# A change to a kernel

A Trainium2 kernel in raw Bass. Each change is traced through the code before it is run; then its result is given, and at the end why.

## The inputs

From the reference program:

~~~python
D_MODEL = 1024
BATCH = 1
SEQ = 512
DEPTH = 1
CHUNK = 64
QBLOCK = 128
A_HEADS = 8
A_HEAD_DIM = 64
A_WIDTH = A_HEADS * A_HEAD_DIM
KV_RANK = 128
IDX_HEADS = 8
IDX_DIM = 64
IDX_TOPK_MAX = 256
IDX_W_SCALE = (IDX_HEADS ** -0.5) * (IDX_DIM ** -0.5)
ATTN_SCALE = A_HEAD_DIM ** -0.5
NUM_BUCKETS = 32
MAX_DISTANCE = 128
B_HEADS = 4
B_KEY_DIM = 128
B_VAL_DIM = 128
B_WIDTH = B_HEADS * B_VAL_DIM
B_FDIM = B_HEADS * B_KEY_DIM
COL_AQ = A_WIDTH
COL_CKV = KV_RANK
COL_IQ = IDX_HEADS * IDX_DIM
COL_IK = IDX_DIM
COL_IW = IDX_HEADS
COL_HQ = B_FDIM
COL_HF = B_FDIM
COL_HI = B_WIDTH
COL_HG = B_WIDTH
IN_WIDTH = COL_AQ + COL_CKV + COL_IQ + COL_IK + COL_IW + COL_HQ + COL_HF + COL_HI + COL_HG
N_EXPERTS = 64
TOP_K = 8
N_GROUPS = 8
TOPK_GROUPS = 4
EXPERT_DIM = 256
SHARED_DIM = 256
ROUTED_SCALE = 2.5
MOE_BLOCK = 512
DEEPNORM_ALPHA = (2 * DEPTH) ** 0.25
DEEPNORM_BETA = (8 * DEPTH) ** -0.25
kernel_name = "hybrid_dsa_hgrn2_moe_deepnorm_adaln"
def setup_inputs(seed: int = 0) -> dict:
    key = jax.random.key(seed)
    ks = jax.random.split(key, 26)
    L, D = DEPTH, D_MODEL
    nrm = jax.random.normal
    f32 = jnp.float32
    return {
        "x": nrm(ks[0], (BATCH, SEQ, D), f32),
        "c": nrm(ks[1], (BATCH, D), f32),
        "w_ada": nrm(ks[2], (L, D, 6 * D), f32) * (0.1 * D ** -0.5),
        "b_ada": nrm(ks[3], (L, 6 * D), f32) * 0.02,
        "w_in": nrm(ks[4], (L, D, IN_WIDTH), f32) * D ** -0.5,
        "kv_norm_g": 1.0 + 0.02 * nrm(ks[5], (L, KV_RANK), f32),
        "w_uk": nrm(ks[6], (L, A_HEADS, A_HEAD_DIM, KV_RANK), f32) * KV_RANK ** -0.5,
        "w_uv": nrm(ks[7], (L, A_HEADS, KV_RANK, A_HEAD_DIM), f32) * (DEEPNORM_BETA * KV_RANK ** -0.5),
        "rel_bias": nrm(ks[8], (NUM_BUCKETS, A_HEADS), f32) * 0.5,
        "hgrn_lb": nrm(ks[9], (L, B_FDIM), f32),
        "gnorm_g": 1.0 + 0.02 * nrm(ks[10], (L, B_VAL_DIM), f32),
        "w_out": nrm(ks[11], (L, D, D), f32) * (DEEPNORM_BETA * D ** -0.5),
        "ln1_g": 1.0 + 0.02 * nrm(ks[12], (L, D), f32),
        "ln1_b": 0.02 * nrm(ks[13], (L, D), f32),
        "w_router": nrm(ks[14], (L, D, N_EXPERTS), f32) * D ** -0.5,
        "router_bias": 0.01 * nrm(ks[15], (L, N_EXPERTS), f32),
        "w_gate": nrm(ks[16], (L, N_EXPERTS, D, EXPERT_DIM), f32) * D ** -0.5,
        "w_up": nrm(ks[17], (L, N_EXPERTS, D, EXPERT_DIM), f32) * D ** -0.5,
        "w_down": nrm(ks[18], (L, N_EXPERTS, EXPERT_DIM, D), f32) * (DEEPNORM_BETA * EXPERT_DIM ** -0.5),
        "ws_gate": nrm(ks[19], (L, D, SHARED_DIM), f32) * D ** -0.5,
        "ws_up": nrm(ks[20], (L, D, SHARED_DIM), f32) * D ** -0.5,
        "ws_down": nrm(ks[21], (L, SHARED_DIM, D), f32) * (DEEPNORM_BETA * SHARED_DIM ** -0.5),
        "ln2_g": 1.0 + 0.02 * nrm(ks[22], (L, D), f32),
        "ln2_b": 0.02 * nrm(ks[23], (L, D), f32),
    }
def setup_inputs(seed=0):
    import zlib
    import numpy as np
    out = dict(_drawn_inputs(seed))
    spreads = {}
    factors = {'kv_norm_g': 5.013, 'gnorm_g': 2.901, 'ln2_g': 2.823, 'ln2_b': 2.909}
    for name, (base, spread) in spreads.items():
        noise = np.random.default_rng([zlib.crc32(name.encode()), seed]).standard_normal(out[name].shape)
        drawn = base * np.exp(spread * noise) if base else spread * noise
        out[name] = __import__('jax').numpy.asarray(drawn.astype(out[name].dtype))
    for name, factor in factors.items():
        out[name] = (out[name] * factor).astype(out[name].dtype)
    return out
~~~

## The kernel

This version passes the check below. Parts that the changes do not touch are left out, as marked.

~~~python
from contextlib import ExitStack
import concourse.bass as bass
import numpy as np
from concourse import mybir
F32 = mybir.dt.float32
BF16 = mybir.dt.bfloat16
F32R = mybir.dt.float32r
I32 = mybir.dt.int32
ALU = mybir.AluOpType
ACT = mybir.ActivationFunctionType
AX_X = mybir.AxisListType.X
P = 128
T, D = 512, 1024
NT = T // P
KD = D // P
# ... lines 16 to 18 left out
NE, ED, NG, TG, EK = 64, 256, 8, 4, 8
KF = ED // P
# ... lines 21 to 24 left out
NEG = -1.0e30
FILL = -3.0e38
TAKEN = -3.4e38
RING = 4
W = 512
NBIAS = 640
# ... lines 31 to 36 stand in the diff
    out = [(s // (2 * m) == t // (2 * m)) & (s % (2 * m) < m) & (t % (2 * m) >= m) for m in LEVELS]
    return np.stack(out + [s == t], 1).astype(np.uint8).reshape(P, -1)
def bucket_onehot():
    starts = [8, 12, 16, 23, 32, 46, 64, 91]
    out = np.zeros((32, NBIAS), np.float32)
    for m in range(NBIAS):
# ... lines 43 to 51 left out
def build(nc, x, c, w_ada, b_ada, w_in, kv_norm_g, w_uk, w_uv, rel_bias, hgrn_lb, gnorm_g, w_out,
          ln1_g, ln1_b, w_router, router_bias, w_gate, w_up, w_down, ws_gate, ws_up, ws_down,
          ln2_g, ln2_b, out):
# ... lines 55 to 65 left out
    u2_d = nc.dram_tensor("u2_rows", (T, D), F32).ap()
    y_d = nc.dram_tensor("expert_rows", (T * EK + P, D), F32).ap()
    with ExitStack() as ctx:
        def sb(name, shape, dt=F32, at=ctx):
            return at.enter_context(nc.sbuf_tensor(name, shape, dt))
        def sem(name):
            return ctx.enter_context(nc.semaphore(name))
        ps = [ctx.enter_context(nc.psum_tensor(f"ps{i}", [P, 512], F32)) for i in range(8)]
# ... lines 74 to 77 left out
        onesb = sb("onesb", [P, P], BF16)
        trib = sb("trib", [P, P], BF16)
        slot_row = sb("slot_row", [P, P])
        tok = sb("tok", [P, NT, 2], BF16)
        fk = sb("fk", [P, 2, HB * T])
        with ExitStack() as over:
# ... lines 84 to 89 stand in the diff
        stat = sb("stat", [P, 64])
        kT, qT = fk[:, 0, :], fk[:, 1, :]
        x1 = fk[:].rearrange("p a (b d) -> p (a b) d", d=D)
        mods = vg[:].rearrange("p t a n -> p (t a n)").rearrange("p (m d) -> p m d", d=D)
        lnrow = aqT[:].rearrange("p a t -> p (a t)").rearrange("p (m d) -> p m d", d=D)
        trunk = ctx.enter_context(ExitStack())
# ... lines 96 to 99 left out
        big1 = sb("big1", [P, 4, 1024], at=trunk)
# ... lines 101 to 121 left out
        vg4, fk4, ring1, ring2, ring3 = [a.rearrange("p j n -> p (j n)").rearrange("p (j n) -> p j n", n=D)
# ... lines 123 to 133 left out
        ke_tok = uT[:, 0:4, :]
        state = ya
        q_lat = uT
        biasT = big2[:].rearrange("p a (b n) -> p (a b) n", n=512)
        PT = big1[:].rearrange("p a (h n) -> p a h n", n=P)
        yaT = iqT
# ... lines 140 to 153 stand in the diff
        sel1 = sb("sel1", [P, 2, NT, P], BF16)
        gates = sb("gates", [P, NT, NE])
        akey = sb("akey", [P, NT, NE])
        posr = sb("posr", [P, NT, MAXPASS * NE + 8])
        idx = sb("idx", [P, 4], I32)
        low = sb("low", [P, 2])
# ... lines 160 to 162 left out
        rt = sb("rt", [P, 6, NT * NE])
        grp = sb("grp", [P, NT * 8 * 12])
        maskb = sb("maskb", [P, NT, NE], BF16)
        nit = sb("nit", [1, 2], I32)
        SHARED = 1
        u2T = wx[:].rearrange("p u a n -> p (u a n)")[:, RING * KD * W:(RING + 1) * KD * W].rearrange("p (b n) -> p b n", n=T)
# ... lines 169 to 237 left out
        ln_loaded = sem("ln_loaded")
# ... lines 239 to 241 left out
        x1_ready = sem("x1_ready")
# ... lines 243 to 245 left out
        v_seq = sem("v_seq")
        a_seq = sem("a_seq")
        p_seq = sem("p_seq")
        class Steps:
            def __init__(self, eng, own):
                self.eng, self.own, self.n = eng, own, 0
# ... lines 252 to 254 left out
            def wait(self):
                self.eng.wait_ge(self.own, self.n)
        units = [("ada", [(0, 0, 4)]), ("ada", [(0, 4, 8)]), ("ada", [(D, 0, 4)]), ("ada", [(D, 4, 6), (D, 6, 8)])]
# ... lines 258 to 262 left out
        for n, (kind, parts) in enumerate(units):
            filled[n % RING] += 16 * (1 if kind == "ada" else len(parts))
            full_at.append(filled[n % RING])
# ... lines 266 to 270 left out
        def unit_full(eng, n):
            eng.wait_ge(ring_full[n % RING], full_at[n])
        def unit_free(eng, n):
            if units[n][0] == "ada":
                eng.wait_ge(ada_used, used_before[n][0])
            else:
                eng.wait_ge(z_done, used_before[n][1])
# ... lines 278 to 283 left out
        def normalise(dve, step, r, dst, t):
# ... lines 285 to 295 left out
            step(dve.tensor_scalar(r, r, stat[:, 16:17], stat[:, 34:35], ALU.subtract, ALU.mult))
            step.wait()
        NB = UNROLL * 6
# ... lines 299 to 306 left out
        route_ready = sem("route_ready")
        tri8_ready = sem("tri8_ready")
        gu_done = sem("gu_done")
        silu_ready = sem("silu_ready")
        h_ready = sem("h_ready")
# ... lines 312 to 316 left out
        y2_done = sem("y2_done")
# ... lines 318 to 324 left out
        low_ready = sem("low_ready")
        idx_ready = sem("idx_ready")
        xg_zero = sem("xg_zero")
        gathered = [sem(f"gathered{i}") for i in range(2)]
        xt2_done = sem("xt2_done")
# ... lines 330 to 335 stand in the diff
        yg_summed = sem("yg_summed")
        diag_ready = sem("diag_ready")
        tile_taken = sem("tile_taken")
        scale_ready = sem("scale_ready")
        normed = sem("normed")
        row_out = sem("row_out")
        last_out = sem("last_out")
        out_stored = sem("out_stored")
        tri8 = sb("tri8", [P, 64])
        cnt = sb("cnt", [P, MAXPASS, NE])
        base = sb("base", [P, MAXPASS, NE])
# ... lines 347 to 353 stand in the diff
        wu_v = w_up[0].rearrange("e (p j) n -> e p (j n)", j=KD)
        wd_v = w_down[0].rearrange("e (p j) n -> e p (j n)", j=KF)
        VIRT = NT
        def slot_weights(s):
# ... lines 358 to 369 stand in the diff
                j = KD if src.shape[0] == D else KF
                sp.dma_start(dst, src.rearrange("(p j) n -> p (j n)", j=j)).then_inc(shared_loaded, 16)
            def load(s, e, parts=range(3)):
# ... lines 373 to 388 stand in the diff
            for b_ in range(2):
                sp.wait_ge(gathered[b_], 16)
            load(1, 1, (0, 1))
            load(2, 2, (2,))
            load(3, 3, (0,))
            sp.wait_ge(y2_done, VIRT)
            load(1, 1, (2,))
            n_steps = steps(sp)
# ... lines 397 to 401 left out
            def first_row(col):
                return sp.value_load(base_i[0:1, bass.ds(col, 1)], min_val=0, max_val=T * EK)
            n16 = sp.snap(n_steps * 16)
            with sp.Fori(0, n_steps - UNROLL, UNROLL) as i:
                i16 = sp.snap(i * 16)
                for u in range(UNROLL):
                    done = sp.snap(i + (VIRT + u + 1))
                    stored = sp.snap(i16 + (u + 4) * 16)
                    row = first_row(i + u)
                    e = sp.snap((i + (UNROLL + u)) % NE)
                    sp.wait_ge(gu_done, done)
                    load(u, e, (0, 1))
                    sp.wait_ge(y2_done, done)
                    load(u, e, (2,))
                    store(u, row, done, stored)
            for u in range(UNROLL):
                done = sp.snap(n_steps + (VIRT + u + 1 - UNROLL))
                row = first_row(n_steps + (u - UNROLL))
# ... lines 420 to 425 stand in the diff
                else:
                    sp.wait_ge(last_out, 1)
                sp.dma_start(out_t[:, t, :], x1[:, t, :]).then_inc(out_stored, 16)
            sp.wait_ge(out_stored, 16 * NT)
        def pool_tail(pool):
# ... lines 431 to 438 left out
            pool.memset(posr[:, :, MAXPASS * NE:], -1.0e6).then_inc(xg_zero, 1)
# ... lines 440 to 451 left out
            n_steps = steps(pool)
            last, zero = pool.alloc_register("last_row"), pool.alloc_register("row_zero")
            pool.reg_mov(zero, 0)
            def expert(i, u):
                pool.wait_ge(idx_ready, i + (u + 3))
                pool.reg_add(last, zero, T - 1)
                gather((u + 2) % 4, u % 2, last)
            for u in range(UNROLL):
                expert(0, u)
                pool.wait_ge(y2_left, VIRT)
                pool.wait_ge(y2_right, VIRT)
# ... lines 463 to 465 left out
                pool.tensor_tensor(acc[:, u, :], acc[:, u, :], x1[:, u, :], ALU.add).then_inc(sum_ready, 1)
            with pool.Fori(UNROLL, n_steps, UNROLL) as i:
                for u in range(UNROLL):
                    expert(i, u)
            pool.wait_ge(y_stored, 16 * n_steps + 64)
# ... lines 471 to 477 stand in the diff
                    t, k = (m - NB) // EK, (m - NB) % EK
                    if k < ON_DVE:
                        pool.wait_ge(yg_added, t + 1)
                    else:
                        pool.wait_ge(yg_summed, ON_PE * t + (k - ON_DVE) // 2 * 2 + 2)
                pool.indirect_dma_start(out=yg[:, m % NB, :], out_offset=None, in_=y_d[0:T * EK, :],
                                        in_offset=bass.IndirectOffsetOnAxis(ap=slot8i[:, m:m + 1], axis=0),
                                        bounds_check=last, oob_is_err=False).then_inc(yg_loaded[m % NB // 2], 16)
# ... lines 486 to 491 stand in the diff
                act.wait_ge(gu_done, n + 1)
                if not isinstance(n, int) or n >= 2:
                    act.wait_ge(ht_done, n - 1)
                act.activation(hs[:, u % 2, :], ps[u % 2][:, 0:ED], ACT.Silu).then_inc(silu_ready, 1)
            def turned(n, u):
                act.wait_ge(ht_done, n + 1)
                if not isinstance(n, int) or n >= 2:
                    act.wait_ge(y2_done, n - 1)
                act.activation(hT_hi[:, u % 2, :, :], ps[4][:, 0:ED].rearrange("p (j n) -> p j n", n=P),
                               ACT.Copy).then_inc(ht_ready, 1)
            def shared_out(t):
                act.wait_ge(y2_done, t + 1)
                act.wait_ge(u2_stored[0], 32)
                act.wait_ge(u2_stored[1], 32)
                act.activation(acc[:, t, 0:512], ps[6][:], ACT.Copy).then_inc(y2_left, 1)
                act.activation(acc[:, t, 512:1024], ps[7][:], ACT.Copy).then_inc(y2_right, 1)
            silu_gate(0, 0)
            silu_gate(1, 1)
            turned(0, 0)
# ... lines 511 to 540 stand in the diff
                        act.wait_ge(yg_summed, d - DIAGS + 1)
                    g = t * EK + ON_DVE + d % ON_PE
                    act.activation(diag[:, d % DIAGS, :], ident[:], ACT.Copy, scale=gate8[:, g:g + 1]).then_inc(diag_ready, 1)
            act.wait_ge(gu_done, n_steps + VIRT)
            act.wait_ge(xt2_dve, n_steps + 1)
            act.wait_ge(xt2_act, n_steps + 1)
# ... lines 547 to 557 left out
                                   bias=stat[:, 16 * t + 13:16 * t + 14]).then_inc(normed, 1)
        def pe_tail(pe, turn_u2, router):
            def gate_up(n, u, s, lhs):
                if not isinstance(n, int) or n >= 2:
                    pe.wait_ge(h_ready, n - 1)
                for k, w in enumerate(slot_weights(s)[0:2]):
# ... lines 564 to 569 stand in the diff
                if not isinstance(n, int) or n >= 1:
                    pe.wait_ge(ht_lo_ready, n)
                for j in range(KF):
                    mm = pe.transpose(ps[4][:, j * P:(j + 1) * P], hs[:, u % 2, j::KF], ident[:])
                mm.then_inc(ht_done, 1)
            def down(n, u, s, weights):
                pe.wait_ge(ht_lo_ready, n + 1)
                pe.wait_ge(wd_ready, weights)
                if not isinstance(n, int) or n >= 1:
                    pe.wait_ge(y2_left, n)
                    pe.wait_ge(y2_right, n)
                hi, lo = (w[:].rearrange("p (j n) -> p j n", j=KF) for w in (wd_hi, wd_lo[s]))
                passes = [(a, w, j) for j in range(KF) for a, w in ((hT_hi, hi), (hT_hi, lo), (hT_lo, hi))]
                for half in range(2):
                    for k, (a, w, j) in enumerate(passes):
                        mm = pe.matmul(ps[6 + half][:], a[:, u % 2, j, :], w[:, j, half * 512:half * 512 + 512],
                                       start=(k == 0), stop=(k == len(passes) - 1))
                mm.then_inc(y2_done, 1)
            def places():
                pe.wait_ge(mask_ready, 1)
                for t in range(NT):
                    for q in range(t):
                        pe.matmul(ps[2][:, t * NE:(t + 1) * NE], onesb[:], maskb[:, q, :], start=(q == 0), stop=False)
                    pe.matmul(ps[2][:, t * NE:(t + 1) * NE], trib[:], maskb[:, t, :], start=(t == 0), stop=True)
                for t in range(NT):
                    mm = pe.matmul(ps[3][:, 0:NE], onesb[:], maskb[:, t, :], start=(t == 0), stop=(t == NT - 1))
                mm.then_inc(pos_done, 1)
            def tokens_of(n, k):
                pe.wait_ge(hot_ready, n + 1)
                if not isinstance(n, int) or n >= 1:
# ... lines 600 to 603 left out
            def turn_rows(buf):
# ... lines 605 to 607 left out
                mm.then_inc(xt2_done, 1)
            def shared_gate_up(t, first=0, last=2 * KD):
                if first == 0 and t >= 2:
                    pe.wait_ge(h_ready, t - 1)
                for m in range(first, last):
                    k, j = m // KD, m % KD
                    mm = pe.matmul(ps[t % 2][:, k * ED:(k + 1) * ED], u2T[:, j, t * P:(t + 1) * P],
                                   slot_weights(SHARED)[k][:, j, :], start=(j == 0), stop=(j == KD - 1))
                if last == 2 * KD:
                    mm.then_inc(gu_done, 1)
# ... lines 618 to 633 left out
            turn_h(2, 2)
            down(2, 2, SHARED, 1)
            pe.wait_ge(gathered[0], 16)
            turn_rows(0)
            turn_h(3, 3)
            down(3, 3, SHARED, 1)
# ... lines 640 to 649 stand in the diff
                    down(i + (VIRT + u - 1), u - 1, (u - 1) % UNROLL, i + (u + 1))
                turn_h(i + (VIRT + u), u)
            for u in range(UNROLL):
                expert(0, u)
            with pe.Fori(UNROLL, n_steps, UNROLL) as i:
                for u in range(UNROLL):
                    expert(i, u)
            down(n_steps + (VIRT - 1), UNROLL - 1, UNROLL - 1, n_steps + 1)
            pe.wait_ge(xt2_act, n_steps + 1)
            pe.wait_ge(xt2_dve, n_steps + 1)
            for t in range(NT):
                if t >= 2:
                    pe.wait_ge(tile_taken, t - 1)
                for k in range(ON_DVE, EK):
# ... lines 664 to 666 left out
                    for half in range(2):
                        mm = pe.matmul(ps[2 * (t % 2) + half][:], diag[:, d % DIAGS, :],
                                       yg[:, m % NB, half * 512:half * 512 + 512], start=(k == ON_DVE), stop=(k == EK - 1))
                    mm.then_inc(yg_summed, 1)
        def dve_tail(dve, step):
# ... lines 672 to 674 left out
                step(ins)
                step.wait()
            def gate_times_up(n, u):
                dve.wait_ge(silu_ready, n + 1)
                dve.tensor_tensor(hs[:, u % 2, :], hs[:, u % 2, :], ps[u % 2][:, ED:2 * ED], ALU.mult).then_inc(h_ready, 1)
            def weights_low(s, n):
# ... lines 681 to 686 stand in the diff
                                  hT_hi[:, u % 2, :, :].bitcast(F32), ALU.subtract).then_inc(ht_lo_ready, 1)
            weights_low(SHARED, 1)
            dve.wait_ge(rout_exp, 1)
            dve.wait_ge(tri8_ready, 2)
            seq(dve.tensor_scalar(sc, sc, 1.0, None, ALU.add))
            seq(dve.reciprocal(sc, sc))
            seq(dve.tensor_tensor(sel.rearrange("p (t e) -> p t e", e=NE), sc.rearrange("p (t e) -> p t e", e=NE),
                                  rbias[:].unsqueeze(1).broadcast_to([P, NT, NE]), ALU.add))
            for g in range(G):
                step(dve.max(grp[:, 8 * g:8 * g + 8], sel[:, 8 * g:8 * g + 8]))
            step.wait()
            seq(dve.tensor_tensor(gs[:, 0:G], grp[:, 0:8 * G:8], grp[:, 1:8 * G:8], ALU.add))
            gate_times_up(0, 0)
            g4 = gs[:, 0:G].rearrange("p (t g) -> p t g", g=NG)
            other = g4.unsqueeze(2).broadcast_to([P, NT, NG, NG])
            this = g4.unsqueeze(3).broadcast_to([P, NT, NG, NG])
# ... lines 703 to 705 left out
            seq(dve.tensor_tensor(tmp2.rearrange("p (t n) -> p t n", n=NG * NG), tmp2.rearrange("p (t n) -> p t n", n=NG * NG),
                                  tri8[:].unsqueeze(1).broadcast_to([P, NT, NG * NG]), ALU.mult))
            seq(dve.tensor_tensor(tmp, tmp, tmp2, ALU.add))
            seq(dve.tensor_reduce(gs[:, G:2 * G], tmp.rearrange("p (g h) -> p g h", h=NG), AX_X, ALU.add))
            seq(dve.tensor_scalar(gs[:, 2 * G:3 * G], gs[:, G:2 * G], float(TG), None, ALU.is_lt))
            seq(dve.tensor_scalar(gs[:, 3 * G:4 * G], gs[:, 2 * G:3 * G], -1.0, -FILL, ALU.add, ALU.mult))
            grouped = lambda a: a.rearrange("p (g e) -> p g e", e=8)
            seq(dve.tensor_tensor(grouped(sel), grouped(sel), gs[:, 2 * G:3 * G].unsqueeze(2).broadcast_to([P, G, 8]), ALU.mult))
            seq(dve.tensor_tensor(grouped(sel), grouped(sel), gs[:, 3 * G:4 * G].unsqueeze(2).broadcast_to([P, G, 8]), ALU.add))
            for t in range(NT):
                step(dve.max(grp[:, 8 * t:8 * t + 8], sel[:, t * NE:(t + 1) * NE]))
            step.wait()
            for t in range(NT):
                step(dve.match_replace(sel[:, t * NE:(t + 1) * NE], grp[:, 8 * t:8 * t + 8], sel[:, t * NE:(t + 1) * NE], TAKEN))
# ... lines 720 to 722 left out
            turned_low(0, 0)
# ... lines 724 to 726 left out
            e_rows = lambda a: a.unsqueeze(1).broadcast_to([P, NT, NE])
            by_e = lambda a: a.rearrange("p (t e) -> p t e", e=NE)
            SHIFT = 1.0e6
            def shifted_places():
                dve.wait_ge(pos_done, 1)
                dve.wait_ge(xg_zero, 3)
                seq(dve.scalar_tensor_tensor(out=tmp2, in0=m_, scalar=SHIFT, in1=ps[2][:, 0:NT * NE], op0=ALU.mult, op1=ALU.add))
                seq(dve.tensor_scalar(posr[:, :, 0:NE], by_e(tmp2), -SHIFT, None, ALU.add))
            def counts():
                for r in range(MAXPASS):
                    step(dve.tensor_scalar(cnt[:, r, :], ps[3][:, 0:NE], float(-P * r), 0.0, ALU.add, ALU.max))
                seq(dve.tensor_reduce(grp[0:1, 40:41], ps[3][0:1, 0:NE], AX_X, ALU.max))
            def passes():
                for r in range(1, MAXPASS):
                    step(dve.tensor_scalar(posr[:, :, r * NE:(r + 1) * NE], by_e(tmp2), -SHIFT - P * r, None, ALU.add))
                seq(dve.tensor_scalar(cnt[:], cnt[:], float(P), None, ALU.min))
                seq(dve.tensor_copy(grow[:], ones[:, 0:1].broadcast_to([P, MAXPASS * NE])))
                seq(dve.tensor_tensor_scan(flat(base), grow[:], flat(cnt), 0.0, ALU.mult, ALU.add))
                seq(dve.tensor_tensor(flat(base), flat(base), flat(cnt), ALU.subtract))
                seq(dve.tensor_copy(base_i[:], base[0:1].rearrange("p r e -> p (r e)")))
                seq(dve.tensor_scalar(grp[0:1, 41:42], grp[0:1, 40:41], float(P), None, ALU.is_gt))
# ... lines 748 to 754 stand in the diff
                seq(dve.reciprocal(grp[:, 36:40], grp[:, 32:36]))
                seq(dve.scalar_tensor_tensor(out=gates[:], in0=gates[:], scalar=ROUTED_SCALE,
                                             in1=grp[:, 36:40].unsqueeze(2).broadcast_to([P, NT, NE]), op0=ALU.mult, op1=ALU.mult))
            def slot_keys():
                seq(dve.scalar_tensor_tensor(out=by_e(tmp), in0=by_e(tmp2), scalar=1.0 - SHIFT, in1=e_rows(base[:, 0, :]),
                                             op0=ALU.add, op1=ALU.add))
                for r in range(1, MAXPASS):
                    seq(dve.tensor_tensor(cnt[:, 0, :], base[:, r, :], base[:, r - 1, :], ALU.subtract))
                    seq(dve.tensor_scalar(cnt[:, 0, :], cnt[:, 0, :], float(-P), None, ALU.add))
# ... lines 764 to 767 left out
            def output_slots(tiles):
                for t in tiles:
                    seq(dve.max(slot8[:, t, :], akey[:, t, :]))
                    seq(dve.tensor_scalar(slot8i[:, t * EK:(t + 1) * EK], slot8[:, t, :], -1.0, None, ALU.add))
                    hit = rt[:, 4:6, :].rearrange("p a n -> p (a n)").rearrange("p (k e) -> p k e", e=NE)
                    seq(dve.tensor_tensor(hit, akey[:, t, :].unsqueeze(1).broadcast_to([P, EK, NE]),
                                          slot8[:, t, :].unsqueeze(2).broadcast_to([P, EK, NE]), ALU.is_equal))
                    seq(dve.tensor_tensor(hit, hit, gates[:, t, :].unsqueeze(1).broadcast_to([P, EK, NE]), ALU.mult))
                    seq(dve.tensor_reduce(gate8[:, t * EK:(t + 1) * EK], hit, AX_X, ALU.add))
            def one_hots(n, col, k):
                if not isinstance(n, int) or n >= 2:
                    dve.wait_ge(idx_done, n - 1)
                dve.tensor_tensor(sel1[:, k % 2, :, :], slot_row[:].unsqueeze(1).broadcast_to([P, NT, P]),
                                  col.broadcast_to([P, NT, P]), ALU.is_equal).then_inc(hot_ready, 1)
            def indices(n, k):
                dve.wait_ge(idx_done, n + 1)
                dve.tensor_scalar(low[:, k % 2:k % 2 + 1], ps[5][:, 1:2], float(OOB), None, ALU.add).then_inc(low_ready, 1)
# ... lines 785 to 788 left out
            one_hots(1, posr[:, :, 1:2], 1)
            counts()
            indices(0, 0)
            turned_low(1, 1)
            indices(1, 1)
# ... lines 794 to 805 stand in the diff
                dve.wait_ge(y2_done, i + (VIRT + u + 1))
# ... lines 807 to 830 stand in the diff
                dve.wait_ge(r_std, NT + t + 1)
                seq(dve.reciprocal(st[:, 14:15], st[:, 15:16]))
                dve.scalar_tensor_tensor(out=st[:, 13:14], in0=st[:, 12:13], scalar=-1.0, in1=st[:, 14:15],
                                         op0=ALU.mult, op1=ALU.mult).then_inc(scale_ready, 1)
            dve.wait_ge(sum_ready, NT)
            dve.wait_ge(ln_loaded, 64)
            for t in range(NT):
# ... lines 838 to 859 left out
                if t >= 1:
                    dve.wait_ge(normed, t)
                    seq(dve.tensor_tensor(acc[:, t - 1, :], acc[:, t - 1, :], lnrow[:, 0, :], ALU.mult))
                    dve.tensor_tensor(x1[:, t - 1, :], acc[:, t - 1, :], lnrow[:, 1, :], ALU.add).then_inc(row_out, 1)
# ... lines 864 to 866 left out
            seq(dve.tensor_tensor(r, r, lnrow[:, 0, :], ALU.mult))
            dve.tensor_tensor(x1[:, NT - 1, :], r, lnrow[:, 1, :], ALU.add).then_inc(last_out, 1)
        block = ctx.enter_context(nc.Block())
        @block.sync
        def _(sp):
            def load_unit(n):
# ... lines 873 to 875 left out
                if kind == "ada":
                    slot = ring[:, n % RING, :, :].rearrange("p j n -> p (j n)").rearrange("p (j n) -> p j n", n=D)
                    for k, (col, j0, j1) in enumerate(parts):
                        sp.dma_start(slot[:, j0 % 4:j0 % 4 + j1 - j0, :], ada_v[:, j0:j1, col:col + D])\
# ... lines 880 to 884 left out
            def load_rows(k):
                sp.dma_start(row_buf[k], ada_v[:, 4 * (k % 2):4 * (k % 2) + 4, (2 + k // 2) * D:(3 + k // 2) * D])\
# ... lines 887 to 912 left out
            sp.dma_start(vbias_d, vb.unsqueeze(1).broadcast_to([HA, P, NBIAS])).then_inc(vb_stored, 16)
# ... lines 914 to 948 left out
        def _(act):
# ... lines 950 to 957 left out
            small_load(bcol[:], b_ada[0, 0:2 * D].rearrange("(m p j) -> p m j", m=2, j=KD))
            act.wait_ge(ring_full[1], 16)
            small_load(kvg[:], kv_norm_g[0:1, :].broadcast_to([P, R]))
            small_load(gng[:], gnorm_g[0:1, :].broadcast_to([P, DK]))
# ... lines 962 to 965 left out
            small_load(rbias[:], router_bias[0:1, :].broadcast_to([P, NE]))
# ... lines 967 to 974 left out
            def evac(dst, func=ACT.Identity, src=None, scale=1.0):
                n = zc[0]
                act.wait_ge(z_done, n + 1)
                act.activation(dst, ps[n % 4][:] if src is None else src(ps[n % 4]), func, scale=scale).then_inc(z_evac, 1)
# ... lines 979 to 982 left out
            for t in range(NT):
                act.wait_ge(z_done, zc[0] + 1)
                act.activation(iw[:, t, :], ps[zc[0] % 4][:, 0:8], ACT.Copy, scale=IDX_SCALE)
# ... lines 986 to 996 left out
            act.activation(vb[:, 0:512], ps[5][0:HA, :], ACT.Copy)
            act.activation(vb[:, 512:NBIAS], ps[6][0:HA, 0:128], ACT.Copy).then_inc(vb_ready, 1)
# ... lines 999 to 1024 left out
            for n, dst in enumerate(rest):
# ... lines 1026 to 1031 left out
                if n == 2:
                    act.wait_ge(ct_done, 1)
                    act.activation(cT[:], ps[4][:], ACT.Copy).then_inc(ct_ready, 1)
# ... lines 1035 to 1037 left out
            for c_ in range(NT - 1):
                act.wait_ge(ket_done, c_ + 1)
                act.activation(ke_tok[:, c_, :], ps[c_][:], ACT.Copy).then_inc(ket_ready, 1)
# ... lines 1041 to 1047 left out
            def latent_query(i):
# ... lines 1049 to 1052 left out
                act.activation(q_lat[:, h, :], ps[2 + i % 2][:], ACT.Copy, scale=ATTN_SCALE).then_inc(ql_ready, 1)
            def features(c_):
# ... lines 1055 to 1057 left out
                act.activation(ybT[:, :, c_ * P:(c_ + 1) * P], ps[c_ % 2][:].rearrange("p (h n) -> p h n", n=P),
                               ACT.Copy).then_inc(ybt_ready, 1)
# ... lines 1060 to 1073 left out
            for m in range(3):
                act.dma_start(mods[:, m, :], mods_d[2 * m:2 * m + 2, :].rearrange("u n -> (u n)").unsqueeze(0).broadcast_to([P, D]))\
                    .then_inc(mods_loaded, 16)
            act.dma_start(mods[:, 3, :], b_ada[0:1, 5 * D:6 * D].broadcast_to([P, D])).then_inc(mods_loaded, 16)
# ... lines 1078 to 1080 left out
            act.dma_start(lnrow[:, 0, :], ln1_g[0:1, :].broadcast_to([P, D])).then_inc(ln_loaded, 16)
            act.dma_start(lnrow[:, 1, :], ln1_b[0:1, :].broadcast_to([P, D])).then_inc(ln_loaded, 16)
            for s in range(NSTEP):
# ... lines 1084 to 1093 left out
                if 0 <= s - 1 < NT * HA:
# ... lines 1095 to 1099 left out
                    act.activation(PT[:, 0:b + 1, h, :],
                                   ps[2 + n % 2][:, 0:P * (b + 1)].rearrange("p (k n) -> p k n", n=P),
                                   ACT.Copy).then_inc(pt_ready, 1)
                if s >= 2 and (s - 2) % 4 == 3 and s - 2 < NT * HA:
# ... lines 1104 to 1107 left out
                    act.activation(oT[:, g % 2, :], ps[4 + g % 2][:], ACT.Copy).then_inc(ot_ready, 1)
                if s >= 4 and (s - 4) % 8 == 7 and s - 4 < NT * HA:
                    b = (s - 4) // 8
                    act.wait_ge(yat_done, b + 1)
                    act.activation(yaT[:, :, b * P:(b + 1) * P], ps[7][:].rearrange("p (k n) -> p k n", n=P),
                                   ACT.Copy).then_inc(yat_ready, 1)
            for t in range(NT + 1):
# ... lines 1115 to 1117 left out
                if t >= 1:
                    for k in range(2):
                        act.wait_ge(u2t_done, 2 * t + k - 1)
                        act.activation(u2T[:, 4 * k:4 * k + 4, (t - 1) * P:t * P],
                                       ps[4 + k][:].rearrange("p (j n) -> p j n", n=P), ACT.Copy).then_inc(u2t_ready, 1)
            act.wait_ge(shared_loaded, 48)
            act.wait_ge(u2_ready, NT)
            act.activation(wd_hi[:], flat_weights(SHARED)[2], ACT.Copy).then_inc(wd_hi_ready, 1)
            act_tail(act)
        @block.tensor
        def _(pe):
# ... lines 1129 to 1152 left out
            def feature_tile(unit, col):
                bank = z_bank()
                for j in range(KD):
                    if unit == Z0 and col == 0:
                        pe.wait_ge(ut_ready, j + 1)
                    mm = pe.matmul(bank[:], ring[:, unit % RING, j, col:col + P], uT[:, j, :],
                                   start=(j == 0), stop=(j == KD - 1))
                mm.then_inc(z_done, 1)
            def token_tile(unit, t, col, w):
                bank = z_bank()
                for j in range(KD):
                    mm = pe.matmul(bank[:, 0:w], uT[:, j, t * P:(t + 1) * P], ring[:, unit % RING, j, col:col + w],
# ... lines 1165 to 1351 left out
            def router(t):
# ... lines 1353 to 1355 left out
                for j in range(KD):
                    mm = pe.matmul(ps[6][:, t * NE:(t + 1) * NE], u2T[:, j, t * P:(t + 1) * P], wr[:, j, :],
# ... lines 1358 to 1377 left out
        def _(dve):
            step = Steps(dve, v_seq)
            def ada_terms(w, j0, dst, used, late=False):
                for j in range(j0, j0 + 4):
# ... lines 1382 to 1387 left out
                    if j == j0 + 3:
                        ins.then_inc(used, 1)
# ... lines 1390 to 1417 left out
            for n in range(4):
# ... lines 1419 to 1421 left out
                ada_terms(ring[:, n, :, :].rearrange("p j n -> p (j n)").rearrange("p (j n) -> p j n", n=D), 4 * (n % 2),
# ... lines 1423 to 1476 left out
            dve.scalar_tensor_tensor(out=ke, in0=kT, scalar=0.0, in1=qe, op0=ALU.min,
                                     op1=ALU.subtract).then_inc(lf_dve, 1)
# ... lines 1479 to 1487 left out
            def merge(L):
                li = len(LEVELS) if L == 0 else L - 1
                for h in range(HB):
                    dve.wait_ge(att_done, 4 * L + h + 1)
                    dve.copy_predicated(at_[:, h * 512:(h + 1) * 512].rearrange("p (c n) -> p c n", n=P),
                                        lmask[:, li, :].unsqueeze(1).broadcast_to([P, NT, P]),
                                        ps[4 + h][:].rearrange("p (c n) -> p c n", n=P)).then_inc(att_used, 1)
            for l, m in enumerate(LEVELS):
# ... lines 1496 to 1498 left out
                dve.tensor_tensor(dec.rearrange("p (n w) -> p n w", w=2 * m), bv,
                                  bv[:, :, m - 1:m].broadcast_to([P, HB * T // (2 * m), 2 * m]),
                                  ALU.subtract).then_inc(dif_ready, 1)
# ... lines 1502 to 1519 left out
            dve.tensor_tensor(dec.rearrange("p (n w) -> p n w", w=P), bv, bv[:, :, P - 1:P].broadcast_to([P, 16, P]),
                              ALU.subtract).then_inc(dif_ready, 1)
# ... lines 1522 to 1524 left out
            for t in range(NT):
                v = vg[:, t, 1, :].rearrange("p (h n) -> p h n", n=DK)
                step(dve.tensor_tensor(v, v, gng[:].unsqueeze(1).broadcast_to([P, HB, DK]), ALU.mult))
# ... lines 1528 to 1542 left out
            for c_ in range(NT):
# ... lines 1544 to 1554 left out
                step(dve.tensor_tensor(adaacc[:, 0, :].rearrange("p (h n) -> p h n", n=DK),
                                       ps[4 + c_ % 2][:].rearrange("p (h n) -> p h n", n=DK),
                                       small[:, 28:32].unsqueeze(2).broadcast_to([P, HB, DK]), ALU.mult))
# ... lines 1558 to 1563 left out
            for s in range(NSTEP):
# ... lines 1565 to 1574 left out
                if s >= 3 and (s - 3) % 8 == 7 and s - 3 < NT * HA:
# ... lines 1576 to 1582 left out
                    dve.tensor_tensor(ya[:].rearrange("p (h e) -> p h e", e=DA),
                                      ps[6][:].rearrange("p (h e) -> p h e", e=DA),
                                      small[:, 96 + 8 * b:104 + 8 * b].unsqueeze(2).broadcast_to([P, HA, DA]),
# ... lines 1586 to 1588 left out
            dve.wait_ge(ln_loaded, 32)
            step(dve.tensor_tensor(r1[:, 0, :], lnrow[:, 1, :], mods[:, 2, :], ALU.mult))
            step.wait()
            step(dve.tensor_tensor(mods[:, 1, :], mods[:, 1, :], r1[:, 0, :], ALU.add))
            step(dve.tensor_tensor(mods[:, 2, :], mods[:, 2, :], lnrow[:, 0, :], ALU.mult))
            step.wait()
            for t in range(NT):
# ... lines 1596 to 1617 left out
                step(dve.tensor_tensor(r, r, lnrow[:, 0, :], ALU.mult))
                step.wait()
                dve.tensor_tensor(x1[:, t, :], r, lnrow[:, 1, :], ALU.add).then_inc(x1_ready, 1)
                dve.wait_ge(x1_ready, t + 1)
            dve_tail(dve, step)
def kernel(**inputs):
# ... lines 1624 to 1627 left out
    names = ["x", "c", "w_ada", "b_ada", "w_in", "kv_norm_g", "w_uk", "w_uv", "rel_bias", "hgrn_lb", "gnorm_g", "w_out",
             "ln1_g", "ln1_b", "w_router", "router_bias", "w_gate", "w_up", "w_down", "ws_gate", "ws_up", "ws_down",
             "ln2_g", "ln2_b"]
    arrays, args = {}, []
    for name in names:
        a = _np.ascontiguousarray(inputs[name])
        arrays[f"in_{name}"] = a
        args.append(nc.dram_tensor(f"in_{name}", a.shape, mybir.dt.from_np(a.dtype), kind="ExternalInput").ap())
    out = nc.dram_tensor("out_0", (1, T, D), F32, kind="ExternalOutput").ap()
# ... lines 1637 to 1640 left out
~~~

## The check

Each version is built for the chip and then run in the instruction-level simulator with its race detector on. The run must end, and the outputs must be finite and agree with the reference within bounds. A version can fail by a data race, a semaphore race, a deadlock, NaN or inf, wrong values, a read of memory that it has not written, or a refusal by the build. The simulator fills memory that was never written with NaN and refuses most reads of bytes that still belong to an earlier tile.

## Change 1, to the kernel above

~~~diff
--- before.py
+++ after.py
@@ -31,6 +31,7 @@
 LEVELS = [64, 32, 16, 8, 4, 2, 1]
 MAXPASS = NT
 UNROLL = 4
+J3 = 4
 OOB = 4096
 def level_masks():
     s, t = np.arange(P)[:, None], np.arange(P)[None, :]
@@ -84,6 +85,8 @@
             wd_hi = sb("wd_hi", [P, KF * D], F32R, at=over)
             hT_lo = sb("hT_lo", [P, 2, KF, P], F32R, at=over)
         vg = sb("vg", [P, NT, 2, 512])
+        with ExitStack() as over:
+            gu_hi = sb("gu_hi", [P, 2, J3, ED], F32R, at=over)
         aqT = sb("aqT", [P, 4, T])
         rbias = sb("rbias", [P, NE])
         wr = sb("wr", [P, KD, NE])
@@ -140,14 +143,18 @@
         r1, u2 = big1[:, 0:2, :], big1[:, 2:4, :]
         trunk.close()
         with ExitStack() as over:
-            wd_lo = []
+            gu_lo, wd_lo = [], []
             for s in range(UNROLL):
-                sb(f"over_gate_up{s}", [P, 4 * D], at=over)
+                gu_lo.append(sb(f"gu_lo{s}", [P, 2, KD, ED], F32R, at=over))
                 wd_lo.append(sb(f"wd_lo{s}", [P, KF * D], F32R, at=over))
         wx = sb("wx", [P, UNROLL, 6, D])
         acc = sb("acc", [P, NT, D])
         xg = sb("xg", [P, 2, D])
-        xT = sb("xT", [P, 2, KD, P])
+        with ExitStack() as over:
+            xT_hi = sb("xT_hi", [P, J3, P], F32R, at=over)
+            xT_lo = sb("xT_lo", [P, J3, P], F32R, at=over)
+        xT = sb("xT", [P, 2 * J3 + KD - J3, P])
+        xT_raw = xT[:, 2 * J3:, :]
         yb_ = sb("yrow", [P, 2, D])
         hs = sb("hs", [P, 2, ED])
         hT_hi = sb("hT_hi", [P, 2, KF, P], F32R)
@@ -330,6 +337,11 @@
         xt2_act = sem("xt2_act")
         xt2_dve = sem("xt2_dve")
         w_full = [sem(f"w_full{i}") for i in range(UNROLL)]
+        gu_full = [sem(f"gu_full{i}") for i in range(UNROLL)]
+        hi_used = sem("hi_used")
+        xt_raw_ready = sem("xt_raw_ready")
+        gu_hi_ready = sem("gu_hi_ready")
+        gu_lo_ready = sem("gu_lo_ready")
         y_stored = sem("y_stored")
         yg_loaded = [sem(f"yg_loaded{i}") for i in range(NB // 2)]
         yg_added = sem("yg_added")
@@ -347,7 +359,7 @@
         grow = sb("grow", [P, MAXPASS * NE])
         base_i = sb("base_i", [1, MAXPASS * NE], I32)
         yg = wx[:].rearrange("p a b d -> p (a b) d")
-        diag = xT[:].rearrange("p a j n -> p (a j) n")
+        diag = xT
         def pair_loaded(eng, m):
             eng.wait_ge(yg_loaded[m % NB // 2], 32 * (m // NB + 1))
         wg_v = w_gate[0].rearrange("e (p j) n -> e p (j n)", j=KD)
@@ -358,12 +370,15 @@
             w = wx[:, s, :, :].rearrange("p a n -> p (a n)")
             return (w[:, 0:2048].rearrange("p (j n) -> p j n", j=KD), w[:, 2048:4096].rearrange("p (j n) -> p j n", j=KD),
                     w[:, 4096:6144].rearrange("p (j n) -> p j n", j=KF))
+        def gate_up_weights(s):
+            return wx[:, s, 0:4, :].rearrange("p a n -> p (a n)").rearrange("p (k j n) -> p k j n", k=2, j=KD)
         def flat_weights(s):
             w = wx[:, s, :, :].rearrange("p a n -> p (a n)")
             return w[:, 0:2048], w[:, 2048:4096], w[:, 4096:6144]
         def steps(eng):
             eng.wait_ge(route_ready, 1)
-            return eng.value_load(nit[0:1, 0:1], min_val=NE, max_val=MAXPASS * NE)
+            more = eng.value_load(nit[0:1, 0:1], min_val=0, max_val=(MAXPASS - 1) * NE)
+            return eng.snap(more + NE)
         def sync_tail(sp):
             sp.wait_ge(rows_used, ROWS)
             for dst, src in zip(flat_weights(SHARED), (ws_gate[0], ws_up[0], ws_down[0])):
@@ -373,16 +388,13 @@
                 for k in parts:
                     dst, src = flat_weights(s)[k], (wg_v, wu_v, wd_v)[k]
                     sp.dma_start(dst, src[e] if isinstance(e, int) else src[bass.ds(e, 1)].rearrange("o p n -> (o p) n"))\
-                        .then_inc(w_full[s], 16)
+                        .then_inc(w_full[s] if k == 2 else gu_full[s], 16)
             for t in range(NT):
                 if t == NT - 1:
                     sp.wait_ge(wo_done, NT)
                     load(0, 0)
                 sp.wait_ge(u2_ready, t + 1)
                 sp.dma_start(u2_d[t * P:(t + 1) * P, :], u2[:, t % 2, :]).then_inc(u2_stored[t % 2], 16)
-            sp.wait_ge(x1_ready, NT)
-            sp.dma_start(lnrow[:, 0, :], ln2_g[0:1, :].broadcast_to([P, D])).then_inc(ln_loaded, 16)
-            sp.dma_start(lnrow[:, 1, :], ln2_b[0:1, :].broadcast_to([P, D])).then_inc(ln_loaded, 16)
             load(2, 2, (0, 1))
             load(3, 3, (1, 2))
             sp.wait_ge(gu_done, VIRT)
@@ -420,6 +432,8 @@
                 stored = n16 + u * 16
                 done = sp.snap(sp.to_reg(done), min_val=1, max_val=1024)
                 store(u, row, done, stored)
+            sp.dma_start(lnrow[:, 0, :], ln2_g[0:1, :].broadcast_to([P, D])).then_inc(ln_loaded, 16)
+            sp.dma_start(lnrow[:, 1, :], ln2_b[0:1, :].broadcast_to([P, D])).then_inc(ln_loaded, 16)
             for t in range(NT):
                 if t < NT - 1:
                     sp.wait_ge(row_out, t + 1)
@@ -471,7 +485,8 @@
             for b_ in range(2):
                 pool.wait_ge(gathered[b_], 8 * n_steps + 16)
             for s in range(UNROLL):
-                pool.wait_ge(w_full[s], 12 * n_steps)
+                pool.wait_ge(w_full[s], 4 * n_steps)
+                pool.wait_ge(gu_full[s], 8 * n_steps)
             pool.reg_add(last, zero, T * EK - 1)
             for m in range(NT * EK):
                 if m >= NB:
@@ -486,6 +501,14 @@
         def act_tail(act):
             def weights_high(s):
                 act.activation(wd_hi[:], flat_weights(s)[2], ACT.Copy).then_inc(wd_hi_ready, 1)
+            def gate_up_high(s, loaded, used):
+                act.wait_ge(gu_full[s], loaded)
+                if used is not None:
+                    act.wait_ge(hi_used, used)
+                act.activation(gu_hi[:], gate_up_weights(s)[:, :, 0:J3, :], ACT.Copy).then_inc(gu_hi_ready, 1)
+            def rows_high(n):
+                act.wait_ge(xt2_done, n + 1)
+                act.activation(xT_hi[:], ps[2][:, 0:J3 * P].rearrange("p (j n) -> p j n", n=P), ACT.Copy).then_inc(xt2_act, 1)
             act.wait_ge(rout_done, 1)
             act.activation(rt[:, 0, :], ps[6][:, 0:NT * NE], ACT.Exp, scale=-1.0).then_inc(rout_exp, 1)
             def silu_gate(n, u):
@@ -511,30 +534,40 @@
             shared_out(0)
             turned(1, 1)
             shared_out(1)
+            act.wait_ge(x1_ready, NT)
+            gate_up_high(0, 32, None)
             silu_gate(2, 2)
             silu_gate(3, 3)
             turned(2, 2)
             shared_out(2)
-            act.wait_ge(xt2_done, 1)
-            act.activation(xT[:, 0, 0:4, :], ps[2][:].rearrange("p (j n) -> p j n", n=P), ACT.Copy).then_inc(xt2_act, 1)
+            rows_high(0)
             turned(3, 3)
             shared_out(3)
             n_steps = steps(act)
-            def expert(i, u):
+            def expert(i, u, more=True):
+                first = isinstance(i, int)
+                if not first or u >= 1:
+                    act.wait_ge(y2_done, i + (VIRT + u - 1))
+                    act.wait_ge(w_full[(u - 1) % UNROLL], 4 * i + (16 if u >= 1 else 0))
+                    weights_high((u - 1) % UNROLL)
+                    turned(i + (VIRT + u - 1), u - 1)
+                if more:
+                    gate_up_high((u + 1) % UNROLL, 8 * i + (32 if u < UNROLL - 1 else 64), i + (u + 1))
                 silu_gate(i + (VIRT + u), u)
-                act.wait_ge(xt2_done, i + (u + 2))
-                act.activation(xT[:, (u + 1) % 2, 0:4, :], ps[2][:].rearrange("p (j n) -> p j n", n=P),
-                               ACT.Copy).then_inc(xt2_act, 1)
-                act.wait_ge(y2_done, i + (VIRT + u))
-                act.wait_ge(w_full[u], 12 * i + 48)
-                weights_high(u)
-                turned(i + (VIRT + u), u)
+                rows_high(i + (u + 1))
             for u in range(UNROLL):
                 expert(0, u)
                 act.activation(x1[:, u, :], x1[:, u, :], ACT.Copy, scale=ALPHA).then_inc(x1_scaled, 1)
-            with act.Fori(UNROLL, n_steps, UNROLL) as i:
+            with act.Fori(UNROLL, n_steps - UNROLL, UNROLL) as i:
                 for u in range(UNROLL):
                     expert(i, u)
+            tail = act.snap(act.to_reg(n_steps - UNROLL), min_val=NE - UNROLL, max_val=MAXPASS * NE)
+            for u in range(UNROLL):
+                expert(tail, u, u < UNROLL - 1)
+            act.wait_ge(y2_done, n_steps + (VIRT - 1))
+            act.wait_ge(w_full[UNROLL - 1], 4 * n_steps)
+            weights_high(UNROLL - 1)
+            turned(n_steps + (VIRT - 1), UNROLL - 1)
             def diagonals(t):
                 for d in range(ON_PE * t, ON_PE * (t + 1)):
                     if d >= DIAGS:
@@ -564,6 +597,18 @@
                     for j in range(KD):
                         mm = pe.matmul(ps[u % 2][:, k * ED:(k + 1) * ED], lhs(j), w[:, j, :],
                                        start=(j == 0), stop=(j == KD - 1))
+                mm.then_inc(gu_done, 1)
+            def gate_up_split(n, u):
+                pe.wait_ge(h_ready, n - 1)
+                pe.wait_ge(gu_lo_ready, n - VIRT + 1)
+                raw = gate_up_weights(u)
+                bank = ps[u % 2][:].rearrange("p (k n) -> p k n", n=ED)
+                for j in range(J3):
+                    for k, (a, w) in enumerate(((xT_hi, gu_hi), (xT_hi, gu_lo[u]), (xT_lo, gu_hi))):
+                        mm = pe.matmul(bank, a[:, j, :], w[:, :, j, :], start=(j == 0 and k == 0), stop=False)
+                mm.then_inc(hi_used, 1)
+                for j in range(J3, KD):
+                    mm = pe.matmul(bank, xT_raw[:, j - J3, :], raw[:, :, j, :], start=False, stop=(j == KD - 1))
                 mm.then_inc(gu_done, 1)
             def turn_h(n, u):
                 pe.wait_ge(h_ready, n + 1)
@@ -640,10 +685,8 @@
             n_steps = steps(pe)
             def expert(i, u):
                 tokens_of(i + (u + 2), u)
-                pe.wait_ge(w_full[u], 12 * i + 48)
-                pe.wait_ge(xt2_act, i + (u + 1))
                 pe.wait_ge(xt2_dve, i + (u + 1))
-                gate_up(i + (VIRT + u), u, u, lambda j: xT[:, u % 2, j, :])
+                gate_up_split(i + (VIRT + u), u)
                 pe.wait_ge(gathered[(u + 1) % 2], 8 * i + 16 * ((u + 1) // 2 + 1))
                 turn_rows((u + 1) % 2)
                 if not isinstance(i, int) or u >= 1:
@@ -681,6 +724,17 @@
                 w = flat_weights(s)[2]
                 dve.wait_ge(wd_hi_ready, n)
                 dve.tensor_tensor(wd_lo[s][:], w, wd_hi[:].bitcast(F32), ALU.subtract).then_inc(wd_ready, 1)
+            def gate_up_low(s, n):
+                dve.wait_ge(gu_hi_ready, n + 1)
+                dve.tensor_tensor(gu_lo[s][:, :, 0:J3, :], gate_up_weights(s)[:, :, 0:J3, :], gu_hi[:].bitcast(F32),
+                                  ALU.subtract).then_inc(gu_lo_ready, 1)
+            def rows_low(n):
+                dve.wait_ge(xt2_done, n + 1)
+                dve.tensor_copy(xT_raw, ps[3][:, 0:(KD - J3) * P].rearrange("p (j n) -> p j n", n=P)).then_inc(xt_raw_ready, 1)
+                dve.wait_ge(xt_raw_ready, n + 1)
+                dve.wait_ge(xt2_act, n + 1)
+                dve.tensor_tensor(xT_lo[:], ps[2][:, 0:J3 * P].rearrange("p (j n) -> p j n", n=P), xT_hi[:].bitcast(F32),
+                                  ALU.subtract).then_inc(xt2_dve, 1)
             def turned_low(n, u):
                 dve.wait_ge(ht_ready, n + 1)
                 dve.tensor_tensor(hT_lo[:, u % 2, :, :], ps[4][:, 0:ED].rearrange("p (j n) -> p j n", n=P),
@@ -748,7 +802,7 @@
                 for k in (2, 3):
                     seq(dve.tensor_scalar(grp[0:1, 42:43], grp[0:1, 40:41], float(k * P), None, ALU.is_gt))
                     seq(dve.tensor_tensor(grp[0:1, 41:42], grp[0:1, 41:42], grp[0:1, 42:43], ALU.add))
-                dve.tensor_scalar(nit[0:1, 0:1], grp[0:1, 41:42], float(NE), float(NE), ALU.mult, ALU.add).then_inc(route_ready, 1)
+                dve.tensor_scalar(nit[0:1, 0:1], grp[0:1, 41:42], float(NE), None, ALU.mult).then_inc(route_ready, 1)
             def gate_values():
                 seq(dve.tensor_tensor(gf, sc, m_, ALU.mult))
                 seq(dve.tensor_reduce(grp[:, 32:36], gates[:], AX_X, ALU.add))
@@ -794,12 +848,12 @@
             one_hots(2, posr[:, :, 2:3], 0)
             gate_values()
             passes()
+            gate_up_low(0, 0)
             gate_times_up(2, 2)
             slot_keys()
             gate_times_up(3, 3)
             turned_low(2, 2)
-            dve.wait_ge(xt2_done, 1)
-            dve.tensor_copy(xT[:, 0, 4:8, :], ps[3][:].rearrange("p (j n) -> p j n", n=P)).then_inc(xt2_dve, 1)
+            rows_low(0)
             turned_low(3, 3)
             n_steps = steps(dve)
             def rows_out(i, u):
@@ -807,24 +861,30 @@
                 dve.wait_ge(y_stored, 16 * i + (16 * u + 48))
                 dve.tensor_tensor(yb_[:, u % 2, 0:512], ps[6][:], mods[:, 3, 0:512], ALU.mult).then_inc(y2_left, 1)
                 dve.tensor_tensor(yb_[:, u % 2, 512:1024], ps[7][:], mods[:, 3, 512:1024], ALU.mult).then_inc(y2_right, 1)
-            def expert(i, u):
+            def expert(i, u, more=True):
                 indices(i + (u + 2), u + 2)
                 col = slice(u + 3, u + 4) if isinstance(i, int) else bass.ds(i + (u + 3), 1)
                 one_hots(i + (u + 3), posr[:, :, col], u + 1)
+                if not isinstance(i, int) or u >= 1:
+                    weights_low((u - 1) % UNROLL, i + (u + 1))
+                    turned_low(i + (VIRT + u - 1), u - 1)
+                if more:
+                    gate_up_low((u + 1) % UNROLL, i + (u + 1))
                 gate_times_up(i + (VIRT + u), u)
-                dve.wait_ge(xt2_done, i + (u + 2))
-                dve.tensor_copy(xT[:, (u + 1) % 2, 4:8, :],
-                                ps[3][:].rearrange("p (j n) -> p j n", n=P)).then_inc(xt2_dve, 1)
+                rows_low(i + (u + 1))
                 if not isinstance(i, int) or u >= 1:
                     rows_out(i, u - 1)
-                weights_low(u, i + (u + 2))
-                turned_low(i + (VIRT + u), u)
             for u in range(UNROLL):
                 expert(0, u)
                 output_slots((u,))
-            with dve.Fori(UNROLL, n_steps, UNROLL) as i:
+            with dve.Fori(UNROLL, n_steps - UNROLL, UNROLL) as i:
                 for u in range(UNROLL):
                     expert(i, u)
+            tail = dve.snap(dve.to_reg(n_steps - UNROLL), min_val=NE - UNROLL, max_val=MAXPASS * NE)
+            for u in range(UNROLL):
+                expert(tail, u, u < UNROLL - 1)
+            weights_low(UNROLL - 1, n_steps + 1)
+            turned_low(n_steps + (VIRT - 1), UNROLL - 1)
             rows_out(n_steps, -1)
             def scales(t):
                 st = stat[:, 16 * t:16 * t + 16]
~~~

### Trace

1. Hunks in order.
   - `J3 = 4` is added. `gu_hi` ([P,2,4,256] F32R, 8192 bytes per partition) is allocated and released just before `aqT`.
   - The `over_gate_up` fillers become `gu_lo[s]`. `xT` shrinks from 16 to 12 blocks of 128, with `xT_hi`/`xT_lo` under its first 8. Semaphores `gu_full`, `hi_used`, `xt_raw_ready`, `gu_hi_ready`, `gu_lo_ready` are new. `diag = xT`.
   - `nit` now holds only the extra steps. `w_full` counts part 2 only. The ln2 loads and their `x1_ready` wait leave the head of `sync_tail`; the loads go after the stores.
   - ACT and DVE experts are reordered: the down weights and `turned` lag by one step, and gate/up splitting runs one step ahead. The ACT and DVE tails are peeled.

2. Who lies under `gu_hi`? It is released before `aqT`, and `aqT` is 4*512*4 = 8192 bytes, so `gu_hi` covers exactly `lnrow`. It does not touch `mods`, whose row 3 is still read by `rows_out`. The last ln1 reads precede `x1_ready` reaching NT, and ACT executes `act.wait_ge(x1_ready, NT)` before the first `gate_up_high`. The ln2 loads follow the last `store`, whose data comes from `rows_out` after the last `down`. PE issued that after the last split. The body of `store` is left out, but it takes `done`, and it must follow `y2_left`/`y2_right` to read `yb_`. `ln_loaded` still reaches 64.

3. Does the removed SP wait expose `load(2,2,(0,1))` or `load(3,3,(1,2))`? SP has already waited `wo_done` NT and `u2_ready` NT. The printed work between `u2_ready` and `x1_ready` uses `r`, `lnrow` and `x1`; `r1` is in `big1`. `u2T` sits at wx elements 16384 to 20479, which is slot 2 part 2 and slot 3 part 0. Those loads still follow `gu_done` VIRT.

4. Layout of `gu_lo`: 4*D and 2*8*256 are both 4096 elements, so each slot stays 24 KiB and `gu_lo[s]` aliases `wx[:, s, 0:4]` in (k j n) order. `gate_up_low` subtracts in place, same address for same element; `tensor_tensor` has no two-port mode. Columns j = 4..7 stay raw for `raw[:, :, j, :]`.

5. Load counts.
   - `gu_full[s]` gains 32 per load. Step 0 waits 32. In round i=0 slots 1, 2, 3 wait 32 and slot 0 waits 64. At i=4, u=0 slot 1 waits 64, its second load.
   - Slot 3's parts come separately, but 32 needs both.
   - A reload follows `gu_done` of that step, which itself follows the ACT wait, so no later increment can meet an earlier wait.
   - `w_full`: i=0,u=1 waits 16 on slot 0. i=4,u=0 waits 16 on slot 3 for step 3. i=4,u=1 waits 32. The end waits 4*n_steps.
   - Pool's 4*n_steps and 8*n_steps equal the totals, one load per slot per round.

6. Single-buffered `gu_hi`: can ACT overwrite it too soon? Step m+1's write waits `hi_used` m+1, raised after step m's last hi matmul. DVE's read for step m is covered because PE waited `gu_lo_ready` m+1 first. The `gu_lo` slot was last read at step m-3, earlier in the same chain. PE no longer waits on the DMA directly, but `gu_full`, `gu_hi_ready`, `gu_lo_ready` form a chain.

7. Single-buffered rows: `rows_high(n)` waits `xt2_done` n+1. PE issues that transpose after `gate_up_split` of step n-1, and the Trainium skill's TensorE page states that matmuls complete in program order. DVE's old read of `xT_hi` precedes `xt2_dve` n, which PE waited on. Within a step DVE reads ps[3] while ACT reads ps[2], then waits `xt2_act` before reading ps[2]. No bank is shared at once. `xt_raw_ready` is waited on before `xt2_dve` rises, so PE's one wait covers hi, lo and raw.

8. Down path, step m-1 in expert m. ACT waits `y2_done` VIRT+m-1, so down m-2 has finished with `wd_hi`. `wd_hi_ready` becomes m+1; `weights_low` waits i+u+1 = m+1, and PE's `down` waits `wd_ready` m+1. At u=0, (-1)%4 is 3 and (-1)%2 is 1, the proper slot and buffer. The last step is closed by `weights_low(3, n_steps+1)`.

9. Cycle check at step m.
   - ACT: `turned(m-1)` needs turn_h m-1, hence DVE's `gate_times_up(m-1)`, in its expert m-1. `gate_up_high(m+1)` needs PE's split m.
   - Split m needs `gu_lo_ready` m+1 and `xt2_dve` m+1, both from DVE expert m-1, and `h_ready` for step m-2.
   - DVE: `indices(m+2)` needs tokens_of m+2, first in PE expert m. `weights_low(m-1)`, `turned_low(m-1)` and `gate_up_low(m+1)` depend only on the ACT items above. `rows_out(m-1)` needs down m-1, which needs `turned_low(m-1)`, earlier on DVE, and `rows_out(m-2)`.
   - SP's reload for step m+1 follows `gu_done` of m-3 and store m-4.
   - Start: `gate_up_high(0)` needs only slot 0 and x1. `rows_high(0)` follows `shared_out(2)`, while PE turns rows after down 2. No cycle appears.

10. Loop ends. For 64 steps the ACT and DVE loops run i = 4..56 and the tail is 60; u=3 skips the prefetch. `nit` is 0 to 192, plus NE gives 64 to 256. With the tail bound of 256, the column is at most 262, inside the 264 of `posr`.

11. Operands: the hi and lo tiles are written as F32R by ACT and DVE. The moving operand is [P,2,256] = 512 columns into one 2 KiB bank, with a single start on j=0,k=0; raw F32 matmuls continue with start=False. By the PSUM page of the Trainium skill the first matmul clears the bank's `has_written` bits and the rest accumulate. All partitions start at 0. hi·hi + hi·lo + lo·hi drops only lo·lo.

12. Is `diag` big enough? It now has 12 blocks; `DIAGS` is on a left-out line and cannot be checked. ACT writes it after `gu_done` n_steps+4 and both row counts n_steps+1, so timing holds. Tail tensors after `xT` move down 2 KiB over trunk buffers whose lines are left out; space shrinks.

13. Weighing: no printed line yields a fault. The riskiest access is the in-place and single-buffered `gu_hi`/`gu_lo` traffic, closed by `act.wait_ge(hi_used, used)` together with `pe.wait_ge(gu_lo_ready, n - VIRT + 1)`. The unseen `DIAGS` and the shifted overlays leave some doubt. The forecast is a pass.

Verdict before the run: it passes the check (chance of passing: 82 in 100).

### Result

The version failed with a data race.

~~~text
RaceCondition: Single-core race (core 0)
WRITE(wx) without proper synchronization with prior op READ(big1) which is DVE instruction #441, but this WRITE is only synchronized with DVE instructions through #439. The current op is SDMA packets on HWDGE queue of SP (qSPDynamicHW) engines 0,1,2,3,4,5,6,7,8,9,10,11,12,13,14,15 (#40 on engine 0).
Prior Instruction I-4236 : DVE TensorTensor wait:S[v_seq]>=240 out=[dt.float32@fk_set+3072:[[4096, 128], [1, 1024]]] in=[dt.float32@big1_set+1024:[[4096, 128], [1, 1024]], dt.float32@aqT_set+1024:[[2048, 128], [1, 1024]]] op=AluOpType.add  update:S[x1_ready]++1
Current Instruction I-117 :  SP DMACopy out=[dt.float32@wx_set+22528:[[24576, 128], [1, 2048]]] in=[dt.float32@in_w_down_set+786432:[[2048, 128], [1, 2048]]] queue=qSPDynamicHW mode=Copy oob_is_err=True cce_op=AluOpType.bypass single_packet=False ant_dge_precooked=True  update:S[w_full3]+=16
~~~

## Trying a fix

The unsynchronized write is SP's DMA of w_down into wx+22528. Slot 3 begins at 3*6144 = 18432 and part 2 adds 4096, so this is part 2 of `load(3, 3, (1, 2))`. The prior read is DVE #441, the add of `r` (big1+1024) and `lnrow[:, 1, :]` that writes x1+3072, tile 3, and raises `x1_ready`. `wx` reuses the bytes of `big1`. The last `u2_ready` wait orders SP only through earlier DVE work; the message gives #439. The change deleted `sp.wait_ge(x1_ready, NT)` together with the ln2 loads, though it also guarded the weight loads. SP must again wait for all NT additions. The wait belongs before `load(2, 2, (0, 1))`, as in the passing kernel, so both loads are covered. The moved ln2 loads can stay late.

~~~diff
--- before.py
+++ after.py
@@ -396,4 +396,5 @@
                 sp.wait_ge(u2_ready, t + 1)
                 sp.dma_start(u2_d[t * P:(t + 1) * P, :], u2[:, t % 2, :]).then_inc(u2_stored[t % 2], 16)
+            sp.wait_ge(x1_ready, NT)
             load(2, 2, (0, 1))
             load(3, 3, (1, 2))
~~~

The DVE add that reads `big1` raises `x1_ready` to NT, so both early weight loads now follow it. The position is that of the passing kernel, and DVE needs neither load to produce those counts, so no cycle is added; no bytes or counts change. What remains is what the early stop hid: tensors after the smaller `xT` shifted over trunk buffers, the size of `DIAGS`, and the new split pipeline. Its printed counts close on recounting, so a pass is likely. Chance of passing: 82 in 100.

The patched version passed the check.

The run confirms the cause and the wait; the patched version was not run on a chip. The patch cures the fault and keeps the ln2 loads late. It gives up the overlap of `load(2, 2, (0, 1))` with the last `x1` addition. That load ends 6144 elements below the copy in the message, too far down to reach `big1`, so for this pair the wait could also stand between the loads; no run tested that.

## Why change 1 failed

A DMA may overwrite reused bytes only after their last read has completed, as the message demands. Before the change, SP's `sp.wait_ge(x1_ready, NT)` gave that order, because the count rises when the reading add completes. The Trainium skill's page "Trainium Architecture — The Big Picture" calls unsynchronised concurrent access to the same memory a real hazard, so a chip could take weight bytes into the last tile of `x1`; not run.

The trace in hindsight. Step 3 went wrong. It asked about exactly these loads, noted that the work after `u2_ready` uses `r` and that `r1` is in `big1`, and then checked only where `u2T` lies. It assumed that `wo_done` and `u2_ready` freed everything under these two loads. The printed `big1 = sb("big1", [P, 4, 1024], at=trunk)`, then `trunk.close()`, then `wx = sb("wx", [P, UNROLL, 6, D])` show that `wx` may lie over `big1`. The loads' position right behind the old wait was the sign to follow.

Step 2 credited `act.wait_ge(x1_ready, NT)` correctly for `gu_hi`, but that wait sits on ACT and holds back neither of these two SP loads. Step 13 repeats the miss by ranking `gu_hi`/`gu_lo` as the riskiest place. The counts in steps 5 and 10 recompute correctly, and the patched version passed with them unchanged.

To carry over. When a wait moves or vanishes, check every later instruction on that engine, not just the ones the wait seemed written for: each earlier read or write of bytes that it overwrites, and each earlier write of bytes that it reads, must still be ordered before it by something that remains, such as a wait, also where another buffer used the same bytes.
